# A change to a kernel

A Trainium2 kernel in raw Bass. Each change is traced through the code before it is run; then its result is given, and at the end why.

## The inputs

From the reference program:

~~~python
D_MODEL = 1024
BATCH = 1
SEQ = 256
DEPTH = 2
GRID_W = 64
CTX_LEN = 256
N_MIXERS = 4
Q_BLOCK = 128
ROPE_BASE = 10000.0
EPS = 1e-6
ADA_CHUNKS = 6
RET_HEADS = 4
RET_DK = D_MODEL // RET_HEADS
RET_DV = 2 * RET_DK
RET_CHUNK = 128
DIFF_HEADS = 8
DIFF_DH = D_MODEL // (2 * DIFF_HEADS)
DIFF_DV = 2 * DIFF_DH
NA_HEADS = 16
NA_DH = D_MODEL // NA_HEADS
NA_WIN_H = 8
NA_WIN_W = 16
MLA_HEADS = 16
MLA_Q_RANK = 256
MLA_KV_RANK = 128
MLA_NOPE = 64
MLA_ROPE = 32
MLA_V = 64
MLA_QK = MLA_NOPE + MLA_ROPE
FFN_HIDDEN = -(-8 * D_MODEL // (3 * 256)) * 256
N_MIXERS_2 = 2
D_FF = 4 * D_MODEL
CONV_WIDTH = 31
CONV_DIM = D_MODEL
MLSTM_INNER = 2 * D_MODEL
MLSTM_HEADS = 4
MLSTM_HEAD_DIM = MLSTM_INNER // MLSTM_HEADS
QKV_CONV_WIDTH = 5
CHUNK = 128
N_A = (DEPTH + 1) // 2
N_B = DEPTH // 2
ALPHA = (2 * DEPTH) ** 0.25
BETA = (8 * DEPTH) ** -0.25
LN_EPS = 1e-5
_drawn_inputs = setup_inputs
def setup_inputs(seed=0):
    out = dict(first_inputs(seed))
    for name, value in second_inputs(seed + 1).items():
        if name != "x":
            out[name + "_2"] = value
    return out
def setup_inputs(seed=0):
    import zlib
    import numpy as np
    out = dict(_drawn_inputs(seed))
    spreads = {}
    factors = {'ret_norm_g': 8.0,
     'diff_q_norm_g': 8.0,
     'diff_k_norm_g': 8.0,
     'diff_lambda': 8.0,
     'diff_subln_g': 24.052,
     'ada_b_2': 2.995,
     'conv_b_pw1_2': 8.0,
     'conv_b_dw_2': 8.0,
     'conv_ln_g_2': 35.719,
     'conv_ln_b_2': 41.824,
     'conv_b_pw2_2': 22.635,
     'ml_b_conv_2': 8.0,
     'ml_b_o_2': 26.115,
     'ml_gn_g_2': 28.546,
     'ml_skip_2': 28.586}
    for name, (base, spread) in spreads.items():
        noise = np.random.default_rng([zlib.crc32(name.encode()), seed]).standard_normal(out[name].shape)
        drawn = base * np.exp(spread * noise) if base else spread * noise
        out[name] = __import__('jax').numpy.asarray(drawn.astype(out[name].dtype))
    for name, factor in factors.items():
        out[name] = (out[name] * factor).astype(out[name].dtype)
    return out
~~~

## The kernel

This version passes the check below. Parts that the changes do not touch are left out, as marked.

~~~python
import math
from contextlib import ExitStack
import numpy as np
import concourse.bass as bass
from concourse import mybir
P = 128
D = 1024
LAT = 256
CTX = 256
TOK = LAT + CTX
DC = D // P
GRID_W = 64
RET_HEADS, RET_DK, RET_DV = 4, 256, 512
DIFF_HEADS, DIFF_DH, DIFF_DV = 8, 64, 128
# ... lines 15 to 26 left out
ML_INNER, ML_HEADS, ML_DH, ML_TAPS = 2048, 4, 512, 5
# ... lines 28 to 33 left out
EPS, LN_EPS = 1e-6, 1e-5
ADA_TILES = 48
PHASES = [("ret_qk", 16), ("ret_v", 16), ("ret_g", 16), ("ret_out", 16), ("ffn0_in", 44), ("ffn0_out", 22),
          ("diff_qk", 16), ("diff_v", 8), ("diff_out", 8), ("ffn1_in", 44), ("ffn1_out", 22),
# ... lines 38 to 41 left out
FIRST = {}
_n = 0
for _name, _count in PHASES:
    FIRST[_name] = _n
# ... lines 46 to 65 left out
SLOTS = 4
LOOKAHEAD = SLOTS - 1
ADA_FIRST = 16
ADA_VECTOR = 11
VEC_LAYOUT = [("ret_norm_g", 16), ("diff_q_g", 1), ("diff_k_g", 1), ("subln_g", 1), ("ada_b", 4 * ADA_TILES),
              ("decay", 8), ("b_pw1", 16), ("w_dw", 8 * CONV_W), ("b_dw", 8), ("conv_ln_g", 8),
              ("conv_ln_b", 8), ("b_pw2", 8), ("ln1_g", 16), ("ln1_b", 16), ("ln2_g", 16), ("ln2_b", 16),
# ... lines 73 to 85 stand in the diff
          "xcl_spilled": ("consts_in", 48),
          "sel_in": ("decay_in", 32),
          "mask_in": ("vecs_in", 16),
# ... lines 89 to 97 left out
def program(nc, weights, ada, c_rows_d, x_t, ctx2_t, vecs_d, consts_d, ret_rope_d, ret_decay_d, diff_tab_d, lam_d,
# ... lines 99 to 104 left out
    MUL, ADD, SUB, MAX, MIN = ALU.mult, ALU.add, ALU.subtract, ALU.max, ALU.min
    ctx = ExitStack()
    with ctx:
        base = (nc.sbuf_base + 31) // 32 * 32
        def at(name, shape, offset, dt=F32):
            return nc.alloc_sbuf_tensor_at(name, shape, dt, offset=base + offset)
        K = 1024
# ... lines 112 to 115 left out
        H_AT, ARENA, TMP_AT, CONST_AT = 64 * K, 96 * K, 192 * K, 202 * K
# ... lines 117 to 119 left out
        IDENT = at("ident", [P, P], CONST_AT)
        ONES = at("ones", [P, P], CONST_AT + 512)
# ... lines 122 to 153 left out
        DQ = at("diff_q", [P, 8, LAT], ARENA)
        DK = at("diff_k", [P, 8, TOK], ARENA + 8 * K)
        DV = at("diff_v", [P, 4, 1024], ARENA + 24 * K)
        DO = at("diff_o", [P, 16, DIFF_DV], ARENA + 40 * K)
        DOHI = at("diff_o_hi", [P, 8, LAT], ARENA + 48 * K, F32R)
        DOLO = at("diff_o_lo", [P, 8, LAT], ARENA + 56 * K, F32R)
# ... lines 160 to 174 stand in the diff
        CLO = at("conv_in_lo", [P, CONV_RING, CONV_IN], ARENA + 18 * K, F32R)
        CZ = at("conv_z", [P, 8, TOK], ARENA + 32 * K)
        CACC = at("conv_acc", [P, 4, TOK], ARENA + 48 * K)
# ... lines 178 to 181 left out
        def conv_rows(T, p, first, n=GRID_W):
# ... lines 183 to 198 left out
        MH = at("ml_h", [P, 2, 2048], ARENA + 32 * K)
# ... lines 200 to 228 left out
        PS = [ctx.enter_context(nc.psum_tensor(f"bank{i}", [P, 512], F32)) for i in range(8)]
        sems = {}
        def S(name):
            held = SHARED[name][0] if name in SHARED else name
            if held not in sems:
                sems[held] = ctx.enter_context(nc.semaphore(held))
            return sems[held]
        def N(name, n):
            return (SHARED[name][1] if name in SHARED else 0) + n
        raw_full = [S(f"raw_full{s}") for s in range(SLOTS)]
        ada_full = [S(f"ada_full{s}") for s in range(2)]
        def vec(name, c=0, n=1):
            return VECS[:, VEC[name] + c:VEC[name] + c + n]
# ... lines 242 to 264 left out
        def bank_ready(eng, ph, o, group=0):
# ... lines 266 to 268 left out
            else:
                eng.wait_ge(S("tile_done"), FIRST[ph] + COUNT[ph] // groups * (group + 1))
# ... lines 271 to 277 left out
        DO_TURNS = ((4, (0,)), (5, (1,)), (6, (2, 3)), (7, (4, 5)), (4, (6, 7)))
        block = ctx.enter_context(nc.Block())
        @block.sync
        def _(sp):
# ... lines 282 to 318 left out
            sp.wait_ge(S("silu_c_done"), 3)
# ... lines 320 to 323 left out
            sp.wait_ge(S("ret_y_done"), 16)
# ... lines 325 to 334 left out
            sp.wait_ge(S("tile_done"), FIRST["ffn0_out"])
# ... lines 336 to 357 left out
        def _(pool):
# ... lines 359 to 375 left out
            pool.wait_ge(S("tile_done"), FIRST["ret_g"] + COUNT["ret_g"])
            pool.dma_start(RET_MASK[:, :, :], ret_decay_d[:, 2:4, :]).then_inc(S("mask_in"), 16)
            pool.wait_ge(S("tile_done"), FIRST["ffn0_out"] + COUNT["ffn0_out"])
# ... lines 379 to 381 left out
            for u in range(16):
                dst = DK[:, u, 0:LAT] if u < 8 else DQ[:, u - 8, :]
# ... lines 384 to 386 left out
                pool.tensor_tensor(dst, dst, DRT[:, u % 2, :], ADD).then_inc(S("dqk_rope"), 1)
            pool.wait_ge(S("h_lo_done"), 3 * DC)
            pool.dma_start(X[:, :, LAT:TOK], ctx2_t).then_inc(S("x_in"), 16)
            pool.wait_ge(S("tile_done"), FIRST["ffn1_out"] + COUNT["ffn1_out"])
# ... lines 391 to 417 left out
            pool.wait_ge(S("tile_done"), FIRST["ml_q"] + COUNT["ml_q"])
# ... lines 419 to 440 left out
        def _(pe):
            mm = nc.tensor.matmul
# ... lines 443 to 448 left out
            def gemm_rows(ph, T, m, free, body=8, granted=0, upd0=None):
# ... lines 450 to 452 left out
                def tile(t, i, s):
                    slot, bank = (g0 + s) % SLOTS, s % 8
# ... lines 455 to 461 left out
                    last.then_inc(S("tile_done"), 1)
# ... lines 463 to 467 left out
                for k in range(DC):
                    pe.wait_ge(S("h_lo_done"), m * DC + k + 1)
                    for s in range(LOOKAHEAD):
                        last = split_mm(PS[s][:, 0:T], w((g0 + s) % SLOTS, k * P, P),
                                        (HHI[:, k, 0:T], HLO[:, k, 0:T]), k == 0, k == DC - 1)
                        if k == DC - 1:
                            last.then_inc(S("tile_done"), 1)
# ... lines 475 to 483 left out
            def gemm_cols(ph, T, hi, lo, ready, ready_base, bank_left=None):
                g0, n = FIRST[ph], COUNT[ph]
                for k in range(n):
# ... lines 487 to 496 left out
                    last.then_inc(S("tile_done"), 1)
            def gemm_tokens(ph, group, n_k, hi, lo, n_t, bank0, first_wait):
                g0 = FIRST[ph] + group * n_k
                for k in range(n_k):
# ... lines 501 to 511 left out
                    last.then_inc(S("tile_done"), 1)
# ... lines 513 to 524 left out
            pe.wait_ge(S("silu_c_done"), 1)
            for n in range(ADA_VECTOR, ADA_FIRST):
                pe.wait_ge(S(f"ada_first{n // 4}"), 16 * 4)
                col = 2 * (n - ADA_VECTOR)
# ... lines 529 to 545 left out
            def ret_scores(h, b):
# ... lines 547 to 554 left out
                last.then_inc(S("score_done"), 1)
            def ret_values(h, t):
# ... lines 557 to 561 left out
                for n, (a, v) in enumerate(keys):
                    last = mm(PS[3 + t][:, :], ATT[:, a, i0:i0 + P], RV[:, v, 512 * h:512 * (h + 1)],
                              start=n == 0, stop=n == len(keys) - 1)
                last.then_inc(S("ret_o_done"), 1)
            def ret_turn(h, t):
                pe.wait_ge(S("on_done"), 4 * h + t + 1)
                if h or t:
                    pe.wait_ge(S("ret_y_done"), 4 * h + t)
                for f in range(4):
                    last = nc.tensor.transpose(PS[7][:, f * P:(f + 1) * P], ON[:, t % 2, f * P:(f + 1) * P], IDENT[:, :])
                last.then_inc(S("on_t_done"), 1)
# ... lines 573 to 586 left out
            def ret_bank_left(o):
                if o == 7:
                    pe.wait_ge(S("ret_y_done"), 16)
            gemm_cols("ret_out", TOK, YHI, YLO, "ret_y_lo_done", 0, ret_bank_left)
# ... lines 591 to 598 left out
                gemm_cols(f"ffn{layer}_out", T, fhi, flo, "f_lo_done", FFN_C * layer)
            ffn(0, TOK, 1, 1, 8, ["ffn0_a_free", "ffn0_g_free"])
            pe.wait_ge(S("x_upd"), 16 - DC + 1)
# ... lines 602 to 608 stand in the diff
                    for k in range(DC):
                        pe.wait_ge(S("h_lo_done"), 2 * DC + k + 1)
                        for a in range(LOOKAHEAD):
                            last = split_mm(PS[a][:, :], w((g0 + a) % SLOTS, k * P, P), (HHI[:, k, :], HLO[:, k, :]),
                                            k == 0, k == DC - 1)
                            if k == DC - 1:
                                last.then_inc(S("tile_done"), 1)
                elif LOOKAHEAD <= t < 16:
# ... lines 617 to 619 left out
                    if t >= 4:
                        pe.wait_ge(S("dqk_raw"), t - 3)
                    for k in range(DC):
# ... lines 623 to 650 stand in the diff
            pe.wait_ge(S("v_free"), 24)
            pe.wait_ge(S("dqk_rope"), 16)
            for u in range(16 + 3):
                if u < 16:
# ... lines 655 to 657 left out
                    for m in range(2):
                        part = slice(64 * m, 64 * (m + 1))
                        mm(PS[2 * (u % 2) + m][:, :], DQ[part, h, t * P:(t + 1) * P], DK[part, h, :],
                           start=True, stop=True).then_inc(S("d_score"), 1)
                a = u - 2
                if 0 <= a < 16:
# ... lines 664 to 666 left out
                    for c in range(4):
                        last = nc.tensor.transpose(PS[4 + a % 2][:, c * P:(c + 1) * P],
                                                   DP[:, a % 2, c * P:(c + 1) * P], IDENT[:, :])
                    last.then_inc(S("d_tr"), 1)
                b = u - 3
                if 0 <= b < 16:
# ... lines 673 to 676 left out
                    for c in range(4):
                        last = mm(PS[6 + h % 2][:, t * P:(t + 1) * P], DPT[:, b % 2, c * P:(c + 1) * P],
                                  DV[:, c, h * P:(h + 1) * P], start=c == 0, stop=c == 3)
                    last.then_inc(S("d_pv"), 1)
            def do_turn(i):
                bank, heads = DO_TURNS[i]
                if i == 4:
                    pe.wait_ge(S("do_lo_done"), 1)
                for h in heads:
                    pe.wait_ge(S("d_scaled"), h + 1)
                    for t in range(2):
                        a = h % len(heads) * LAT + t * P
                        last = nc.tensor.transpose(PS[bank][:, a:a + P], DO[:, 2 * h + t, :], IDENT[:, :])
                last.then_inc(S("d_turned"), 1)
            def do_out(k, banks):
                slot = (FIRST["diff_out"] + k) % SLOTS
                pe.wait_ge(S("w_lo_done"), FIRST["diff_out"] + k + 1)
# ... lines 694 to 699 left out
                if banks[-1] == DC - 1:
                    last.then_inc(S("tile_done"), 1)
# ... lines 702 to 719 left out
            def pw1_tile(t):
                pe.wait_ge(S("w_lo_done"), FIRST["pw1"] + t + 1)
# ... lines 722 to 726 left out
                last.then_inc(S("tile_done"), 1)
            def conv_taps(p):
                pe.wait_ge(S("conv_diag_done"), p + 1)
                pe.wait_ge(S("cin_lo_done"), N("cin_lo_done", p + 1))
# ... lines 731 to 744 left out
            for s in range(LOOKAHEAD):
                pe.wait_ge(S("w_lo_done"), FIRST["pw1"] + s + 1)
            for k in range(DC):
                pe.wait_ge(S("h_lo_done"), 4 * DC + k + 1)
                for s in range(LOOKAHEAD):
                    last = split_mm(PS[pw1_bank(s)][:, :], w((FIRST["pw1"] + s) % SLOTS, k * P, P),
                                    (HHI[:, k, :], HLO[:, k, :]), k == 0, k == DC - 1)
                    if k == DC - 1:
                        last.then_inc(S("tile_done"), 1)
# ... lines 754 to 794 left out
            for k in range(DC):
                pe.wait_ge(S("h_lo_done"), 6 * DC + k + 1)
                for s in range(LOOKAHEAD):
                    last = split_mm(PS[s][:, :], w((g0 + s) % SLOTS, k * P, P), (HHI[:, k, :], HLO[:, k, :]),
                                    k == 0, k == DC - 1)
                    if k == DC - 1:
                        last.then_inc(S("tile_done"), 1)
            pe.wait_ge(S("wg_lo_done"), N("wg_lo_done", 1))
            for n in range(LOOKAHEAD, COUNT["up"]):
# ... lines 804 to 806 left out
                if kind == "g":
                    jc, ih = t // 2, t % 2
                    for half in range(2):
                        bank = PS[4 + 2 * ih + half]
# ... lines 811 to 823 left out
                last.then_inc(S("tile_done"), 1)
            for grp in range(2):
                def mv_free(b, grp=grp):
# ... lines 827 to 830 left out
                    elif not grp and b < 6:
                        pe.wait_ge(S("g_copied_dve"), N("g_copied_dve", b - 3))
                    elif not grp:
                        pe.wait_ge(S("g_copied_act"), N("g_copied_act", b - 5))
# ... lines 835 to 880 left out
                    last.then_inc(S("tile_done"), 1)
# ... lines 882 to 904 left out
                    last.then_inc(S("tile_done"), 1)
# ... lines 906 to 928 left out
            pe.wait_ge(S("sel_in"), N("sel_in", 16))
# ... lines 930 to 976 left out
        def _(act):
            def f(out, in_, func, **kw):
                return nc.scalar.activation(out, in_, func, **kw)
            own = Chain(act, S("act_own"))
            def hi(n, slot, first=False):
                act.wait_ge(raw_full[slot], raw_full_value(n, slot))
                if not first:
                    act.wait_ge(S("tile_done"), n - LOOKAHEAD)
                f(WHI[:, slot, :], RAW[:, slot, :], ACT.Copy).then_inc(S("w_hi_done"), 1)
            def hi_ahead(ph, t, s):
                n0 = FIRST[ph] + LOOKAHEAD
                hi(t + n0, (n0 + s) % SLOTS, first=isinstance(t, int) and t + n0 < SLOTS)
            def weights_only(ph):
                tiles(act, COUNT[ph], SLOTS, lambda t, i, s: hi_ahead(ph, t, s))
            def std(q, T, bank, ln=0):
                act.wait_ge(S("sq_used"), DC * (q + 1))
                f(tmp(2, T), PS[bank][:, 0:T], ACT.Sqrt, scale=1.0 / D, bias=vec("eps", ln)).then_inc(S("std_done"), 1)
            def squares(q, T, z, ready, ready_base, bank=0):
                for c in range(DC):
# ... lines 996 to 998 left out
                    f(tmp(3 + c % 2, T), z[:, c, 0:T], ACT.Square).then_inc(S("sq_done"), 1)
# ... lines 1000 to 1011 left out
            def log_sigmoid(q, a, e, u, l, weights=None):
# ... lines 1013 to 1015 left out
                f(e, a, ACT.Exp, scale=-1.0).then_inc(S("ls_exp"), 1)
# ... lines 1017 to 1022 left out
            f(vec("c_cols", 0, 2 * DC), vec("c_cols", 0, 2 * DC), ACT.Silu).then_inc(S("silu_c_done"), 1)
            f(C_ROWS[:, 0:2, :], C_ROWS[:, 0:2, :], ACT.Silu).then_inc(S("silu_c_done"), 1)
            act.wait_ge(S("x_in"), 16)
            for c in range(DC):
                if c >= 2:
                    act.wait_ge(S("sq_used"), c - 1)
                f(tmp(3 + c % 2), X[:, c, :], ACT.Square).then_inc(S("sq_done"), 1)
# ... lines 1030 to 1034 left out
            f(C_ROWS[:, 2:4, :], C_ROWS[:, 2:4, :], ACT.Silu).then_inc(S("silu_c_done"), 1)
            for t in range(16):
                hi_ahead("ret_qk", t, t)
                act.wait_ge(S("qk_lat"), t + 1)
                f(QK[:, t, LAT:TOK], PS[t % 8][:, LAT:TOK], ACT.Copy).then_inc(S("qk_free"), 1)
# ... lines 1040 to 1047 left out
            def ret_gate(t, i, s):
                hi_ahead("ret_g", t, s)
                act.wait_ge(S("tile_done"), t + (FIRST["ret_g"] + 1))
                f(RG[:, t, :], PS[s % 8][:, :], ACT.Silu).then_inc(S("rg_free"), 1)
            tiles(act, 16, 8, ret_gate)
            def ret_exps(h):
                if h:
                    act.wait_ge(S("decay_used"), h)
                for n, col in enumerate((h, 4 + h, h, 4 + h)):
                    last = f(RET_EXP[:, n, :], tmp(n), ACT.Exp, scale=LG[:, col:col + 1])
                last.then_inc(S("decay_exp"), 1)
            act.wait_ge(S("log_gamma_done"), 1)
            act.wait_ge(S("decay_in"), 32)
            ret_exps(0)
            for h in range(RET_HEADS):
                if h + 1 < RET_HEADS:
                    ret_exps(h + 1)
                else:
                    act.wait_ge(S("score_done"), 3 * RET_HEADS)
                for t in range(4):
# ... lines 1068 to 1070 left out
                    f(RSTAT[:, st + 9:st + 10], RSTAT[:, st + 8:st + 9], ACT.Sqrt).then_inc(S("ret_std"), 1)
                    act.wait_ge(S("ret_nmr"), n + 1)
                    if n >= 2:
                        act.wait_ge(S("on_t_done"), n - 1)
                    f(ON[:, t % 2, :], PS[3 + t][:, :], ACT.Identity, scale=RSTAT[:, st + 10:st + 11],
                      bias=RSTAT[:, st + 11:st + 12]).then_inc(S("on_done"), 1)
                    if h == RET_HEADS - 1:
                        if t == 0:
                            act.wait_ge(S("ret_y_done"), 12)
                        for c in range(3 * t, 3 * t + 3):
                            f(YHI[:, c, :], RG[:, c, :], ACT.Copy).then_inc(S("ret_y_hi_done"), 1)
            act.wait_ge(S("ret_y_done"), 16)
            for c in range(12, 16):
                f(YHI[:, c, :], RG[:, c, :], ACT.Copy).then_inc(S("ret_y_hi_done"), 1)
            weights_only("ret_out")
            def ffn(layer, T, q, m, x0):
# ... lines 1087 to 1090 left out
                def tile(t, i, s):
                    hi_ahead(ph, t, s)
                    p = i * 4 + s // 2
                    if s % 2 == 0:
                        act.wait_ge(S("tile_done"), t + (FIRST[ph] + 1))
                        act.wait_ge(S(f"ffn{layer}_g_free"), p + 3)
                        f(tmp(3 + s // 2 % 2, T), PS[s][:, 0:T], ACT.Silu).then_inc(S(f"ffn{layer}_a_free"), 1)
                    else:
                        act.wait_ge(S(f"ffn{layer}_g_free"), p + 5)
                        f(fhi[:, p, 0:T], tmp(s // 2 % 2, T), ACT.Copy).then_inc(S("f_hi_done"), 1)
                tiles(act, COUNT[ph], 8, tile)
                weights_only(f"ffn{layer}_out")
# ... lines 1103 to 1124 stand in the diff
                bank_ready(act, "diff_v", b)
# ... lines 1126 to 1140 stand in the diff
                a = u - 2
                if 0 <= a < 16:
                    act.wait_ge(S("d_tr"), a + 1)
                    if a >= 2:
                        act.wait_ge(S("d_pv"), a - 1)
                    f(DPT[:, a % 2, :], PS[4 + a % 2][:, :], ACT.Copy).then_inc(S("d_pt"), 1)
                e = u - 4
                if 0 <= e and e % 2:
                    h = e // 2
                    act.wait_ge(S("d_pv"), e + 1)
                    f(DO[:, 2 * h:2 * h + 2, :].rearrange("p t n -> p (t n)"), PS[6 + h % 2][:, 0:LAT], ACT.Copy)\
                        .then_inc(S("d_ocopy"), 1)
# ... lines 1153 to 1159 stand in the diff
            weights_only("diff_out")
            f(WDHI[:, :], vec("w_dw", 0, 8 * CONV_W), ACT.Copy).then_inc(S("conv_w_hi_done"), 1)
            ffn(1, LAT, 3, 3, 16)
            h_hi(4, TOK, shifts(2, 0))
            def conv_diag(p):
                if p >= 2:
                    act.wait_ge(S("conv_pe_done"), p - 1)
                for j in range(PE_TAPS[p]):
                    tap = p * CONV_W + CONV_W - PE_TAPS[p] + j
                    f(CDHI[:, p % 2, j, :], IDENT[:, :], ACT.Copy, scale=vec("w_dw", tap))
                    last = f(CDLO[:, p % 2, j, :], IDENT[:, :], ACT.Copy, scale=WDLO[:, tap:tap + 1])
                last.then_inc(S("conv_diag_done"), 1)
            act.wait_ge(S("conv_w_lo_done"), N("conv_w_lo_done", 1))
            for t in range(16):
                p = t // 2
                hi_ahead("pw1", t, t)
                if t == 0:
                    conv_diag(0)
                if t % 2 == 0:
                    act.wait_ge(S("tile_done"), FIRST["pw1"] + t + 1)
                    if p >= 2:
                        act.wait_ge(S("pw1_a_free"), p - 1)
                    f(tmp(3 + p % 2), PS[3 * (p % 2)][:, :], ACT.Sigmoid, bias=vec("b_pw1", 8 + p))\
                        .then_inc(S("pw1_gate_free"), 1)
                else:
# ... lines 1185 to 1187 left out
                    f(CHI[:, p % CONV_RING, :], CIN[:, p % CONV_RING, :], ACT.Copy).then_inc(S("cin_hi_done"), 1)
# ... lines 1189 to 1191 left out
            for c in range(DC):
# ... lines 1193 to 1195 left out
                own(f(tmp(c % 2), CZ[:, c, :], ACT.Silu, scale=vec("conv_ln_g", c), bias=vec("conv_ln_b", c)))
                f(HHI[:, c, :], tmp(c % 2), ACT.Copy).then_inc(S("cz_hi_done"), 1)
            weights_only("pw2")
            def mlp(j, T, q, m, ln):
# ... lines 1200 to 1202 left out
                for n, (ph, ph_out, done) in enumerate(MLP_PARTS[j]):
                    before = done + 8 * (2 * j + n)
                    def tile(t, i, s):
                        hi_ahead(ph, t, s)
                        act.wait_ge(S("tile_done"), t + (FIRST[ph] + 1))
# ... lines 1208 to 1210 left out
                        f(mhi[:, t, 0:T], tmp(3 + s % 2, T), ACT.Square).then_inc(S("m_hi_done"), 1)
# ... lines 1212 to 1216 left out
            for n in range(COUNT["up"]):
# ... lines 1218 to 1225 left out
                if kind == "x":
                    act.wait_ge(S("tile_done"), FIRST["up"] + n + 1)
                    f(XMHI[:, t, :], PS[t % 4][:, :], ACT.Copy).then_inc(S("up_hi_done"), 1)
                elif kind == "z":
                    act.wait_ge(S("tile_done"), FIRST["up"] + n + 1)
                    f(MZ[:, t, :], PS[t % 4][:, 0:LAT], ACT.Silu).then_inc(S("z_free"), 1)
            for b in range(2):
                f(GSUM[0:32, 1024 + 512 * b:1536 + 512 * b], PS[6 + b][0:32, :], ACT.Copy)\
                    .then_inc(S("g_copied_act"), 1)
# ... lines 1235 to 1241 left out
            for c in range(MLC):
# ... lines 1243 to 1245 left out
                f(tmp(c % 2), PS[1 + c % 2][:, :], ACT.Copy).then_inc(S("vt_done"), 1)
# ... lines 1247 to 1263 left out
            act.wait_ge(S("tile_done"), FIRST["ml_k"])
            for grp in range(2):
                for k in range(0 if grp else -2, MLC):
                    if k >= 0:
                        hi_ahead("ml_k", MLC * grp + k, MLC * grp + k)
                    if grp == 0 and k + 2 < MLC:
                        f(XMHI[:, k + 2, :], XC[:, k + 2, :], ACT.Copy).then_inc(S("xc_hi_done"), 1)
                if grp == 0:
                    act.wait_ge(S("xcl_done"), N("xcl_done", 1))
                    act.wait_ge(S("gate_mm"), 32)
                for o in range(1, DC, 2):
                    bank_ready(act, "ml_k", o, grp)
                    f(MK[:, 8 * grp + o, :], PS[o][:, :], ACT.Copy).then_inc(S("k_done"), 1)
# ... lines 1277 to 1280 left out
            for grp in range(2):
                for k in range(4 if grp == 0 else 0, MLC):
                    hi_ahead("ml_q", MLC * grp + k, MLC * grp + k)
                for o in range(1, DC, 2):
                    bank_ready(act, "ml_q", o, grp)
                    f(MQ[:, 8 * grp + o, :], PS[o][:, 0:LAT], ACT.Copy).then_inc(S("q_done_act"), 1)
            def rb_copies(n0, n1):
                for n in range(n0, n1):
                    act.wait_ge(S("rb_mm"), n + 1)
                    f(X[:, n, LAT:TOK], PS[5 + n % 2][:, 0:LAT], ACT.Copy).then_inc(S("rb_copy"), 1)
            def ml_exps(h, d):
                act.wait_ge(S("ml_arg"), 2 * h + d + 1)
                f(MPT(h, d), MPT(h, d), ACT.Exp).then_inc(S("ml_exp"), 1)
# ... lines 1294 to 1307 left out
            f(GN_VAR, GN_VAR, ACT.Sqrt).then_inc(S("ret_std"), 1)
            act.wait_ge(S("ret_nmr"), 17)
            for h in range(ML_HEADS):
                z = MH[:, 0, 512 * h:512 * (h + 1)]
                f(z, z, ACT.Identity, scale=GN_RSTD[:, h:h + 1], bias=GN_NMR[:, h:h + 1]).then_inc(S("hn_done"), 1)
            for c in range(MLC):
                act.wait_ge(S("ml_y_raw"), c + 1)
                f(MYHI[:, c, :], tmp(c % 4, LAT), ACT.Copy).then_inc(S("ml_y_hi"), 1)
# ... lines 1316 to 1318 left out
        def _(dve):
# ... lines 1320 to 1386 left out
            def layer_norm(ln, q, T, z, sum_bank=0):
                dve.wait_ge(S("ln_sum_done"), ln + 1)
                own(V.tensor_scalar(tmp(2, T), PS[sum_bank][:, 0:T], 1.0 / D, None, MUL))
                for c in range(DC):
                    V.tensor_tensor(z[:, c, 0:T], z[:, c, 0:T], tmp(2, T), SUB).then_inc(S("z_centered"), 1)
# ... lines 1392 to 1416 left out
            dve.wait_ge(S("silu_c_done"), 2)
# ... lines 1418 to 1430 left out
            for t in range(16):
# ... lines 1432 to 1435 left out
                dve.wait_ge(S("tile_done"), FIRST["ret_qk"] + t + 1)
# ... lines 1437 to 1439 left out
                V.tensor_tensor(rot[64:128, :], ps[0:64, 0:LAT], ROPE[0:64, 1, par, :], MUL).then_inc(S("qk_lat"), 1)
# ... lines 1441 to 1452 left out
            dve.sem_inc(S("log_gamma_done"), 1)
# ... lines 1454 to 1460 left out
            dve.wait_ge(S("mask_in"), N("mask_in", 16))
# ... lines 1462 to 1469 left out
            def ret_att(h, b):
                if h:
                    dve.wait_ge(S("ret_o_done"), 4 * h)
                dve.wait_ge(S("score_done"), 3 * h + b + 1)
                V.scalar_tensor_tensor(ATT[:, 2 * b:2 * b + 2, :].rearrange("p a n -> p (a n)"), PS[b][:, :],
                                       RET_DK ** -0.5, DECAY_D[:, h % 2, b % 2, :], MUL, MUL).then_inc(S("att_done"), 1)
            def ret_stats(h, t):
                n, st = 4 * h + t, 16 * (t % 2)
                dve.wait_ge(S("ret_o_done"), n + 1)
# ... lines 1479 to 1488 left out
            def ret_gated(h, t):
                dve.wait_ge(S("on_t_done"), 4 * h + t + 1)
                y = RG[:, 4 * h:4 * h + 4, t * P:(t + 1) * P]
                V.tensor_tensor(y, PS[7][:, :].rearrange("p (f n) -> p f n", f=4), y, MUL).then_inc(S("ret_y_done"), 1)
            def ret_lo(c):
                dve.wait_ge(S("ret_y_hi_done"), c + 1)
                V.tensor_tensor(YLO[:, c, :], RG[:, c, :], YHI[:, c, :].bitcast(F32), SUB)\
                    .then_inc(S("ret_y_lo_done"), 1)
# ... lines 1497 to 1509 left out
            dve.wait_ge(S("ret_y_done"), 12)
# ... lines 1511 to 1515 left out
            dve.wait_ge(S("ret_y_done"), 16)
# ... lines 1517 to 1523 left out
            def ffn(layer, T, q, m, x0):
# ... lines 1525 to 1528 left out
                def tile(t, i, s, t0=0):
# ... lines 1530 to 1532 left out
                    if s % 2:
                        p = i * 4 + (s // 2 + t0 // 2)
                        raw = tmp(s // 2 % 2, T)
                        dve.wait_ge(S("tile_done"), t + (FIRST[ph] + t0 + 1))
# ... lines 1537 to 1540 left out
                        V.tensor_tensor(flo[:, p, 0:T], raw, fhi[:, p, 0:T].bitcast(F32), SUB)\
# ... lines 1542 to 1556 left out
                    weights_only("ffn1_out", 6, 114, AREA_E)
                    dve.wait_ge(S("ada_used"), 120)
                    ada_finish(128, 136)
                residual(f"ffn{layer}_out", T, layer, 5, x0)
# ... lines 1561 to 1594 stand in the diff
                bank_ready(dve, "diff_v", b)
                V.tensor_copy(DV[:, b // 2, 0:512], PS[b][:, :]).then_inc(S("v_free"), 1)
            own(V.tensor_tensor(DLAM[:, 0:64], DLAM[:, 0:64], DLAM[:, 64:128], MUL))
            own(V.tensor_tensor(DLAM[:, 128:192], DLAM[:, 128:192], DLAM[:, 192:256], MUL))
            own(V.reduce_sum(DCOL[:, 2:3], DLAM[:, 0:64], AX.X))
            V.reduce_sum(DCOL[:, 3:4], DLAM[:, 128:192], AX.X).then_inc(S("lam_dot"), 1)
            own(V.tensor_scalar(DCOL[:, 1:2], vec("subln_g"), 1.0 - LAMBDA_INIT, None, MUL))
# ... lines 1602 to 1608 stand in the diff
                        dve.wait_ge(S("d_exp"), 2 * (u - 1))
                    for m in range(2):
# ... lines 1611 to 1617 stand in the diff
                    dve.wait_ge(S("d_exp"), 2 * (a + 1))
                    own(V.reciprocal(D_R1[:, a:a + 1], D_S1[:, a:a + 1]))
                    own(V.scalar_tensor_tensor(D_MIX[:, a:a + 1], D_S0[:, a:a + 1], D_R1[:, a:a + 1], DCOL[:, 0:1],
# ... lines 1621 to 1623 left out
                    V.scalar_tensor_tensor(DP[:, a % 2, :], DE[:, a % 2, 1, :], D_MIX[:, a:a + 1],
                                           DE[:, a % 2, 0, :], MUL, ADD).then_inc(S("d_p"), 1)
                if a == 15:
                    V.scalar_tensor_tensor(D_EPS, D_S0, EPS, D_S0, MUL, MUL)
                e = u - 5
                if 0 <= e and e % 2:
                    h = e // 2
                    dve.wait_ge(S("d_ocopy"), h + 1)
                    for t in range(2):
                        n = 2 * h + t
# ... lines 1634 to 1642 stand in the diff
                    last = V.tensor_scalar(DO[:, n, :], DO[:, n, :], D_RSTD[:, n:n + 1], None, MUL)
                last.then_inc(S("d_scaled"), 1)
            def do_lo(i):
                bank, heads = DO_TURNS[i]
# ... lines 1647 to 1649 left out
                V.scalar_tensor_tensor(DOLO[:, part, :].rearrange("p h n -> p (h n)"), PS[bank][:, 0:n * LAT],
                                       DCOL[:, 1:2], DOHI[:, part, :].rearrange("p h n -> p (h n)").bitcast(F32),
                                       MUL, SUB).then_inc(S("do_lo_done"), n)
# ... lines 1653 to 1663 left out
            dve.wait_ge(S("conv_w_hi_done"), N("conv_w_hi_done", 1))
            V.tensor_tensor(WDLO[:, :], vec("w_dw", 0, 8 * CONV_W), WDHI[:, :].bitcast(F32), SUB)\
# ... lines 1666 to 1671 left out
            def conv_input(p):
# ... lines 1673 to 1676 left out
                V.scalar_tensor_tensor(rows[:, :, CONV_PAD:CONV_PAD + GRID_W], a, vec("b_pw1", p), g, ADD, MUL)
                V.scalar_tensor_tensor(rows[:, CONV_ROWS:CONV_ALL - 1, CONV_PAD + GRID_W:CONV_PITCH],
                                       a[:, CONV_ROWS + 1:CONV_ALL, 0:CONV_PAD], vec("b_pw1", p),
                                       g[:, CONV_ROWS + 1:CONV_ALL, 0:CONV_PAD], ADD, MUL)
                V.scalar_tensor_tensor(rows[:, CONV_ROWS + 1:CONV_ALL, 0:CONV_PAD],
                                       a[:, CONV_ROWS:CONV_ALL - 1, edge:GRID_W], vec("b_pw1", p),
# ... lines 1683 to 1685 left out
            def conv_lo(p):
                dve.wait_ge(S("cin_hi_done"), N("cin_hi_done", p + 1))
                V.tensor_tensor(CLO[:, p % CONV_RING, :], CIN[:, p % CONV_RING, :],
                                CHI[:, p % CONV_RING, :].bitcast(F32), SUB).then_inc(S("cin_lo_done"), 1)
            for t in range(16):
# ... lines 1691 to 1694 left out
                dve.wait_ge(S("tile_done"), FIRST["pw1"] + t + 1)
# ... lines 1696 to 1800 left out
            for n in range(COUNT["up"]):
                kind, t = UP[n]
                lo_ahead("up", n, n)
                if n == 0:
                    dve.wait_ge(S("wg_hi_done"), N("wg_hi_done", 1))
# ... lines 1806 to 1809 left out
                    last.then_inc(S("wg_lo_done"), 1)
# ... lines 1811 to 1816 left out
            dve.wait_ge(S("tile_done"), FIRST["up"] + COUNT["up"])
            for b in range(2):
                V.tensor_copy(GSUM[0:32, 512 * b:512 * (b + 1)], PS[4 + b][0:32, :]).then_inc(S("g_copied_dve"), 1)
# ... lines 1820 to 1932 left out
            def ml_args(h):
                if h >= 2:
                    dve.wait_ge(S("ml_num"), 4 * (h - 1))
                for d in range(2):
                    dve.wait_ge(S("rb_copy"), 2 * h + d + 1)
                    for j in range(4):
                        col = (d * 6 + j) * 4 + h
# ... lines 1940 to 1954 left out
            def ml_out(h):
# ... lines 1956 to 1964 left out
                for d in range(2):
                    for t in range(2):
                        n = 2 * d + t
                        dst = MH[:, t, 512 * h:512 * (h + 1)] if d == 0 else MO2[:, t, 1, :]
# ... lines 1969 to 2018 left out
def _rope_angles(quarter):
# ... lines 2020 to 2022 left out
    col = (pos % GRID_W).astype(np.float32)
    return row[None, :] * inv[:, None], col[None, :] * inv[:, None]
def _constants():
# ... lines 2026 to 2040 left out
    row, col = _rope_angles(DIFF_DH // 4)
# ... lines 2042 to 2050 left out
    sel = np.zeros((36, ML_HEADS * P), f32)
# ... lines 2052 to 2068 left out
def kernel(**inputs):
# ... lines 2070 to 2107 left out
    named = {
        "c_cols": np.stack([a["c"][0].reshape(DC, P).T, a["c_ctx"].reshape(DC, P).T], axis=2).reshape(P, 2 * DC),
        "ret_norm_g": _chunks(a["ret_norm_g"][0]),
        "diff_q_g": np.tile(a["diff_q_norm_g"][0], 2)[:, None],
        "diff_k_g": np.tile(a["diff_k_norm_g"][0], 2)[:, None],
# ... lines 2113 to 2134 left out
    consts, ret_rope, ret_decay, diff_tab, sel = _constants()
# ... lines 2136 to 2150 left out
~~~

## The check

Each version is built for the chip and then run in the instruction-level simulator with its race detector on. The run must end, and the outputs must be finite and agree with the reference within bounds. A version can fail by a data race, a semaphore race, a deadlock, NaN or inf, wrong values, a read of memory that it has not written, or a refusal by the build. The simulator fills memory that was never written with NaN and refuses most reads of bytes that still belong to an earlier tile.

## Change 1, to the kernel above

~~~diff
--- before.py
+++ after.py
@@ -73,13 +73,22 @@
               ("ml_b_conv", 16), ("ml_w_conv", 16 * ML_TAPS), ("gn_g", 16), ("skip", 16), ("b_gate", 1), ("gate_sel", 2 * 36),
               ("c_cols", 2 * DC), ("eps", 2)]
 SHARED = {"conv_w_hi_done": ("decay_exp", RET_HEADS),
+          "dk_rows": ("score_done", 12),
+          "dk_spread": ("on_t_done", 16),
+          "d_turned": ("ret_o_done", 16),
+          "dk_hi": ("ret_y_hi_done", 16),
+          "dk_lo": ("ret_y_lo_done", 16),
+          "dk_rstd": ("log_gamma_done", 1),
+          "dk_sel": ("qk_lat", 16),
+          "d_ssq": ("ret_y_done", 16),
+          "d_std": ("silu_c_done", 3),
           "conv_w_lo_done": ("decay_used", RET_HEADS),
           "cin_hi_done": ("on_done", 4 * RET_HEADS),
           "cin_lo_done": ("att_done", 3 * RET_HEADS),
           "wg_hi_done": ("dqk_sq", 16),
-          "wg_lo_done": ("dqk_var", 16),
-          "g_copied_dve": ("dqk_norm", 16),
-          "g_copied_act": ("dqk_std", 16),
+          "wg_lo_done": ("dqk_var", 2),
+          "g_copied_dve": ("dqk_norm", 8),
+          "g_copied_act": ("dqk_std", 2),
           "g_turned": ("dqk_stat", 16),
           "g_added": ("dqk_sin", 16),
           "xcl_done": ("rg_scaled", 16),
@@ -160,15 +169,17 @@
         DTAB = at("diff_tab", [P, 768], ARENA + 64 * K)
         D_COS, D_SIN = DTAB[:, 0:LAT], DTAB[:, LAT:2 * LAT]
         D_BLOCK, D_ROT = DTAB[:, 512:640], DTAB[:, 640:768]
-        DRAWB = at("diff_raw", [P, 4, TOK], ARENA + 68 * K)
+        DSEL = at("diff_sel", [16, 16, 64], ARENA + 68 * K, F32R)
+        DKHI = at("diff_k_hi", [16, TOK], ARENA + 72 * K, F32R)
+        DKLO = at("diff_k_lo", [16, TOK], ARENA + 74 * K, F32R)
         DSQ = at("diff_sq", [P, 2, TOK], ARENA + 76 * K)
-        DRST = at("diff_rst", [P, 2, TOK], ARENA + 80 * K)
         DRT = at("diff_rt", [P, 2, LAT], ARENA + 84 * K)
         DE = at("diff_e", [P, 2, 2, TOK], ARENA + 68 * K)
         DP = at("diff_p", [P, 2, TOK], ARENA + 76 * K)
         DPT = at("diff_pt", [P, 2, TOK], ARENA + 80 * K)
         DLAM = at("diff_lam", [P, 256], ARENA + 86 * K)
-        DCOL = at("diff_col", [P, 192], ARENA + 88 * K)
+        DCOL = at("diff_col", [P, 256], ARENA + 88 * K)
+        D_QR, D_KR = DCOL[:, 160:192], DCOL[:, 192:256]
         D_S0, D_S1, D_R1, D_MIX, D_SSQ, D_EPS, D_VAR, D_RSTD = (DCOL[:, 32 + 16 * i:48 + 16 * i] for i in range(8))
         CIN = at("conv_in", [P, CONV_RING, CONV_IN], ARENA)
         CHI = at("conv_in_hi", [P, CONV_RING, CONV_IN], ARENA + 9 * K, F32R)
@@ -602,7 +613,16 @@
             square_sums(2, TOK, 0)
             pe.wait_ge(S("std_done"), 3)
             g0 = FIRST["diff_qk"]
-            for t in range(16 + 3):
+            def dk_spread(h):
+                if h:
+                    pe.wait_ge(S("dqk_norm"), h)
+                else:
+                    pe.wait_ge(S("dk_sel"), N("dk_sel", 16))
+                    pe.wait_ge(S("dk_lo"), N("dk_lo", 1))
+                sel = DSEL[:, 2 * h:2 * h + 2, :].rearrange("p m n -> p (m n)")
+                mm(PS[4][:, :], sel, DKHI[:, :], start=True, stop=False)
+                mm(PS[4][:, :], sel, DKLO[:, :], start=False, stop=True).then_inc(S("dk_spread"), 1)
+            for t in range(16 + 2):
                 if t == 0:
                     for a in range(LOOKAHEAD):
                         pe.wait_ge(S("w_lo_done"), g0 + a + 1)
@@ -623,28 +643,40 @@
                         last = split_mm(PS[t % 4][:, 0:T], w(slot, k * P, P), (HHI[:, k, 0:T], HLO[:, k, 0:T]),
                                         k == 0, k == DC - 1)
                     last.then_inc(S("tile_done"), 1)
+                if 11 <= t < 15:
+                    dk_spread(2 * (t - 11))
                 u = t - 1
                 if u == 0:
                     pe.wait_ge(S("diff_tab_in"), 32)
                 if 0 <= u < 16:
-                    T = TOK if u < 8 else LAT
+                    bank, n, c = (4, 4, u) if u < 8 else (5, 2, u - 8)
                     pe.wait_ge(S("dqk_sq"), u + 1)
-                    if u >= 2:
-                        pe.wait_ge(S("dqk_var"), u - 1)
-                    mm(PS[4 + u % 2][:, 0:T], D_BLOCK, DSQ[:, u % 2, 0:T], start=True, stop=True)\
-                        .then_inc(S("dqk_stat"), 1)
-                u = t - 3
+                    for b in range(n):
+                        last = mm(PS[bank][:, 16 * b + 2 * c:16 * b + 2 * c + 2], DSQ[:, u % 2, b * P:(b + 1) * P],
+                                  D_BLOCK[:, 0:P:DIFF_DH], start=True, stop=True)
+                    last.then_inc(S("dqk_stat"), 1)
+                u = t - 2
                 if 0 <= u < 16:
-                    pe.wait_ge(S("dqk_norm"), u + 1)
+                    pe.wait_ge(S("dqk_raw"), u + 1)
                     if u >= 2:
                         pe.wait_ge(S("dqk_sin"), u - 1)
                     src = DK[:, u, 0:LAT] if u < 8 else DQ[:, u - 8, :]
                     mm(PS[6 + u % 2][:, 0:LAT], D_ROT, src, start=True, stop=True).then_inc(S("dqk_rot"), 1)
+                if t == 10:
+                    pe.wait_ge(S("dk_rstd"), N("dk_rstd", 1))
+                    for b in range(4):
+                        last = mm(PS[4][0:16, b * P:(b + 1) * P], D_KR[:, 16 * b:16 * b + 16], IDENT[:, :],
+                                  start=True, stop=True)
+                    last.then_inc(S("dk_rows"), 1)
+                if 11 <= t < 15:
+                    dk_spread(2 * (t - 11) + 1)
             def dv_free(b):
                 if b < 4:
                     pe.wait_ge(S("dqk_raw"), 12 + b + 1)
-                elif b < 6:
-                    pe.wait_ge(S("dqk_var"), 14 + b - 4 + 1)
+                elif b == 4:
+                    pe.wait_ge(S("dqk_norm"), 8)
+                elif b == 5:
+                    pe.wait_ge(S("dqk_var"), 2)
                 else:
                     pe.wait_ge(S("dqk_sin"), 14 + b - 6 + 1)
             gemm_tokens("diff_v", 0, 8, HHI, HLO, 4, 0, dv_free)
@@ -1103,22 +1135,24 @@
             ffn(0, TOK, 1, 1, 0)
             squares(2, TOK, X, "x_upd", 8)
             h_hi(2, TOK, shifts(1, 0))
-            for t in range(16 + 3):
-                if t < 16:
-                    T = TOK if t < 8 else LAT
-                    hi_ahead("diff_qk", t, t)
-                    act.wait_ge(S("tile_done"), FIRST["diff_qk"] + t + 1)
-                    if t >= 2:
-                        act.wait_ge(S("dqk_stat"), t - 1)
-                    f(DSQ[:, t % 2, 0:T], PS[t % 4][:, 0:T], ACT.Square).then_inc(S("dqk_sq"), 1)
-                    if t >= 4:
-                        act.wait_ge(S("dqk_norm"), t - 3)
-                    f(DRAWB[:, t % 4, 0:T], PS[t % 4][:, 0:T], ACT.Copy).then_inc(S("dqk_raw"), 1)
-                u = t - 1
-                if 0 <= u < 16:
-                    T = TOK if u < 8 else LAT
-                    act.wait_ge(S("dqk_var"), u + 1)
-                    f(DRST[:, u % 2, 0:T], DRST[:, u % 2, 0:T], ACT.Sqrt).then_inc(S("dqk_std"), 1)
+            for t in range(16):
+                T = TOK if t < 8 else LAT
+                hi_ahead("diff_qk", t, t)
+                act.wait_ge(S("tile_done"), FIRST["diff_qk"] + t + 1)
+                if t >= 2:
+                    act.wait_ge(S("dqk_stat"), t - 1)
+                f(DSQ[:, t % 2, 0:T], PS[t % 4][:, 0:T], ACT.Square).then_inc(S("dqk_sq"), 1)
+                dst = DK[:, t, :] if t < 8 else DQ[:, t - 8, :]
+                f(dst, PS[t % 4][:, 0:T], ACT.Copy, scale=vec("diff_k_g" if t < 8 else "diff_q_g"))\
+                    .then_inc(S("dqk_raw"), 1)
+                if t == 8:
+                    act.wait_ge(S("dqk_var"), 1)
+                    f(D_KR, D_KR, ACT.Sqrt).then_inc(S("dqk_std"), 1)
+                if t == 10:
+                    act.wait_ge(S("dk_rows"), N("dk_rows", 1))
+                    f(DKHI[:, :], PS[4][0:16, :], ACT.Copy).then_inc(S("dk_hi"), 1)
+            act.wait_ge(S("dqk_var"), 2)
+            f(D_QR, D_QR, ACT.Sqrt).then_inc(S("dqk_std"), 1)
             for k in range(8):
                 hi_ahead("diff_v", k, k)
             for b in range(1, 8, 2):
@@ -1126,15 +1160,15 @@
                 f(DV[:, b // 2, 512:1024], PS[b][:, :], ACT.Copy).then_inc(S("v_free"), 1)
             act.wait_ge(S("lam_dot"), 1)
             f(DCOL[:, 2:4], DCOL[:, 2:4], ACT.Exp).then_inc(S("lam_exp"), 1)
-            scale = DIFF_DH ** -0.5
             for u in range(16 + 4):
                 if u < 16:
                     for m in range(2):
                         col = 4 + 2 * (u % 2) + m
+                        q = 16 * (u % 2) + 2 * (u // 2) + m
                         act.wait_ge(S("d_max"), 2 * u + m + 1)
                         if m == 0 and u >= 2:
                             act.wait_ge(S("d_p"), u - 1)
-                        f(DE[:, u % 2, m, :], PS[2 * (u % 2) + m][:, :], ACT.Exp, scale=scale,
+                        f(DE[:, u % 2, m, :], PS[2 * (u % 2) + m][:, :], ACT.Exp, scale=D_QR[:, q:q + 1],
                           bias=DCOL[:, col:col + 1], accum_out=(D_S0, D_S1)[m][:, u:u + 1]).then_inc(S("d_exp"), 1)
                 if u == 16:
                     f(CELL[:, 1:2], ONES[:, 0:1], ACT.Sqrt)
@@ -1153,7 +1187,7 @@
             act.wait_ge(S("d_var"), 1)
             f(D_VAR, D_VAR, ACT.Sqrt).then_inc(S("d_std"), 1)
             for i, (bank, heads) in enumerate(DO_TURNS):
-                act.wait_ge(S("d_turned"), i + 1)
+                act.wait_ge(S("d_turned"), N("d_turned", i + 1))
                 n = len(heads)
                 f(DOHI[:, heads[0]:heads[0] + n, :].rearrange("p h n -> p (h n)"), PS[bank][:, 0:n * LAT], ACT.Copy,
                   scale=DCOL[:, 1:2]).then_inc(S("do_hi_done"), 1)
@@ -1561,34 +1595,40 @@
             ffn(0, TOK, 1, 1, 8)
             inverse_std(2, TOK)
             modulate(2, TOK, *mods(1, 0))
-            for t in range(16 + 3):
+            for t in range(16 + 2):
                 if t < 16:
                     lo_ahead("diff_qk", t, t)
                 if t == 1:
                     dve.wait_ge(S("diff_tab_in"), 32)
-                u = t - 1
-                if 0 <= u < 16:
-                    T = TOK if u < 8 else LAT
-                    dve.wait_ge(S("dqk_stat"), u + 1)
-                    if u >= 2:
-                        dve.wait_ge(S("dqk_norm"), u - 1)
-                    V.tensor_scalar(DRST[:, u % 2, 0:T], PS[4 + u % 2][:, 0:T], 1.0 / DIFF_DH, EPS, MUL, ADD)\
-                        .then_inc(S("dqk_var"), 1)
+                if 3 <= t < 7:
+                    for n in range(4 * (t - 3), 4 * (t - 2)):
+                        V.tensor_scalar(DSEL[:, n, :], ONES[0:16, 0:64], IDENT[0:16, n:n + 1], None, MUL)\
+                            .then_inc(S("dk_sel"), 1)
                 u = t - 2
-                if 0 <= u < 16:
-                    T = TOK if u < 8 else LAT
-                    dst = DK[:, u, :] if u < 8 else DQ[:, u - 8, :]
-                    dve.wait_ge(S("dqk_std"), u + 1)
-                    own(V.reciprocal(DRST[:, u % 2, 0:T], DRST[:, u % 2, 0:T]))
-                    dve.wait_ge(S("dqk_raw"), u + 1)
-                    V.scalar_tensor_tensor(dst, DRAWB[:, u % 4, 0:T], vec("diff_k_g" if u < 8 else "diff_q_g"),
-                                           DRST[:, u % 2, 0:T], MUL, MUL).then_inc(S("dqk_norm"), 1)
-                u = t - 3
                 if 0 <= u < 16:
                     dve.wait_ge(S("dqk_rot"), u + 1)
                     if u >= 2:
                         dve.wait_ge(S("dqk_rope"), u - 1)
                     V.tensor_tensor(DRT[:, u % 2, :], PS[6 + u % 2][:, 0:LAT], D_SIN, MUL).then_inc(S("dqk_sin"), 1)
+                if t == 8:
+                    dve.wait_ge(S("dqk_stat"), 8)
+                    V.tensor_scalar(D_KR, PS[4][:, 0:64], 1.0 / DIFF_DH, EPS, MUL, ADD).then_inc(S("dqk_var"), 1)
+                if t == 9:
+                    dve.wait_ge(S("dqk_std"), 1)
+                    V.reciprocal(D_KR, D_KR).then_inc(S("dk_rstd"), 1)
+                if t == 11:
+                    dve.wait_ge(S("dk_hi"), N("dk_hi", 1))
+                    V.tensor_tensor(DKLO[:, :], PS[4][0:16, :], DKHI[:, :].bitcast(F32), SUB).then_inc(S("dk_lo"), 1)
+                if 11 <= t < 15:
+                    dve.wait_ge(S("dqk_rope"), 8)
+                    for h in (2 * (t - 11), 2 * (t - 11) + 1):
+                        dve.wait_ge(S("dk_spread"), N("dk_spread", h + 1))
+                        V.tensor_tensor(DK[:, h, :], PS[4][:, :], DK[:, h, :], MUL).then_inc(S("dqk_norm"), 1)
+            dve.wait_ge(S("dqk_stat"), 16)
+            V.tensor_scalar(D_QR, PS[5][:, 0:32], 1.0 / DIFF_DH, EPS, MUL, ADD).then_inc(S("dqk_var"), 1)
+            dve.wait_ge(S("dqk_std"), 2)
+            own(V.reciprocal(D_QR, D_QR))
+            own(V.tensor_scalar(D_QR, D_QR, DIFF_DH ** -0.5, None, MUL))
             for k in range(8):
                 lo_ahead("diff_v", k, k)
             for b in range(0, 8, 2):
@@ -1602,7 +1642,6 @@
             dve.wait_ge(S("lam_exp"), 1)
             own(V.tensor_tensor(DCOL[:, 0:1], DCOL[:, 3:4], DCOL[:, 2:3], SUB))
             own(V.tensor_scalar(DCOL[:, 0:1], DCOL[:, 0:1], -LAMBDA_INIT, None, ADD))
-            scale = DIFF_DH ** -0.5
             for u in range(16 + 5):
                 if u < 16:
                     if u >= 2:
@@ -1611,7 +1650,8 @@
                         col = 4 + 2 * (u % 2) + m
                         dve.wait_ge(S("d_score"), 2 * u + m + 1)
                         own(V.reduce_max(DCOL[:, col + 12:col + 13], PS[2 * (u % 2) + m][:, :], AX.X))
-                        V.tensor_scalar(DCOL[:, col:col + 1], DCOL[:, col + 12:col + 13], -scale, None, MUL)\
+                        q = 16 * (u % 2) + 2 * (u // 2) + m
+                        V.tensor_scalar(DCOL[:, col:col + 1], DCOL[:, col + 12:col + 13], D_QR[:, q:q + 1], -1.0, MUL, MUL)\
                             .then_inc(S("d_max"), 1)
                 a = u - 1
                 if 0 <= a < 16:
@@ -1634,9 +1674,9 @@
                         last = V.scalar_tensor_tensor(TMP[:, n * P:(n + 1) * P], DO[:, n, :], 1.0, DO[:, n, :], MUL, MUL,
                                                       accum_out=D_SSQ[:, n:n + 1])
                     last.then_inc(S("d_ssq"), 1)
-            dve.wait_ge(S("d_ssq"), 8)
+            dve.wait_ge(S("d_ssq"), N("d_ssq", 8))
             V.scalar_tensor_tensor(D_VAR, D_SSQ, 1.0 / DIFF_DV, D_EPS, MUL, ADD).then_inc(S("d_var"), 1)
-            dve.wait_ge(S("d_std"), 1)
+            dve.wait_ge(S("d_std"), N("d_std", 1))
             own(V.reciprocal(D_RSTD, D_VAR))
             def do_scale(h):
                 for n in (2 * h, 2 * h + 1):
~~~

### Trace

1. The hunks in order.
- SHARED: nine new aliases (`dk_rows`, `dk_spread`, `d_turned`, `dk_hi`, `dk_lo`, `dk_rstd`, `dk_sel`, `d_ssq`, `d_std`); new bases for `wg_lo_done` (2), `g_copied_dve` (8), `g_copied_act` (2).
- Buffers: `DRAWB` and `DRST` go; `DSEL`, `DKHI`, `DKLO` come at ARENA+68K, 72K, 74K; `DCOL` grows to 256 columns, with `D_QR` and `D_KR` in it.
- PE: loop of 18 trips; statistics into narrow columns of banks 4 and 5; rotation at lag 2; `dk_rows` at t=10; two `dk_spread` calls per trip for t=11..14; new `dv_free`.
- ACT: writes `DK`/`DQ` directly, two `Sqrt` calls, `DKHI` at t=10; the softmax scale comes from `D_QR`.
- ACT tail: `d_turned` wait through `N`.
- DVE: loop of 18 trips with `DSEL`, sine product, `D_KR`, `DKLO` and key scaling; then `D_QR`.
- DVE attention: the maximum is scaled by `D_QR`; waits on `d_ssq` and `d_std` through `N`.

2. Bases. Do the re-based names match the new counts? `dqk_var` rises at t=8 and after the loop: 2. `dqk_norm` rises for h=0..7: 8. `dqk_std` rises twice. `dqk_stat`, `dqk_sin` and `dqk_sq` still rise 16 times. These agree with the table.

3. Do the aliases have one incrementing engine each? `score_done`, `on_t_done` and `ret_o_done` rise on PE, as do their aliases. `ret_y_hi_done` and `silu_c_done` rise on ACT, with `dk_hi` and `d_std`. `ret_y_lo_done`, `qk_lat`, `ret_y_done` and `log_gamma_done` rise on DVE, with their aliases. The old totals are 12, 16, 16, 16, 3, 16, 16, 16 and 1, equal to the bases. No printed wait mixes two producers.

4. Space. `DSEL` is 16·64·4 = 4096 bytes and ends at 72K. `DKHI` and `DKLO` take 2048 bytes each and end at 76K, where `DSQ` starts. `DE` covers 68K to 76K, but ACT writes it only after `d_max`, which follows `d_score`, which PE issues after the spreads and after `v_free` 24. `DCOL` ends at 89K; the printed diff buffers have no neighbour there.

5. Layout. The statistic matmul takes `DSQ[:, u % 2, b*P:(b+1)*P]` as stationary, so output partitions are tokens, and columns 16b+2c+m hold block b, head c, half m. K fills 64 columns, Q fills 32. The product with `IDENT` gives row 2c+m and column token in `PS[4][0:16, :]`. `DSEL` row k, group n is 1 where k=n, so `dk_spread(h)` gives rstd of row 2h+m on partitions 64m..64m+63. For u=2h+t the query column 16*(u%2)+2*(u//2)+m names block t, head h, half m. All agree.

6. Does delaying the key norm change the numbers? The gain is applied before rotation, and rstd is one number per token and half-head. If `D_ROT` stays inside a half-head, the scale commutes with RoPE. For queries the positive scale moves into the exponent, and the bias is minus the raw maximum times the same scale. The algebra holds.

7. Operands. The spread multiplies F32R by F32R with contraction 16 on partitions 0..15. The Trainium skill's page "PSUM — Partial Sum Buffer" says a start flag clears has-written bits over a whole bank, not data. The four row matmuls and the narrow statistics each start and finish alone, so cleared bits lose nothing. The hi/lo pair in `dk_spread` is consecutive. DVE reads one PSUM tensor and one SBUF tensor in the key scaling, which is allowed.

8. Bank 4 hand-over. DVE reads `PS[4][:, 0:64]` after `dqk_stat` 8, reached by PE at t=8 with u=7. From u=8 the statistics use bank 5. PE rewrites bank 4 at t=10 only after `dk_rstd` at 1+1=2, which follows that read through `dqk_var`, `dqk_std` and the reciprocal. ACT reads bank 4 after `dk_rows` 13. No conflict here.

9. The loops by hand, first and middle trips. PE t=2 issues rotation u=0 after `dqk_raw` 1; DVE t=2 waits `dqk_rot` 1. PE t=8 issues u=6, and DVE t=8 waits `dqk_rot` 7, then `dqk_stat` 8, and raises `dqk_var` to 1. ACT t=8 has already issued its hi half of tile 11 before waiting for `dqk_var`, so DVE's `lo_ahead` is served. DVE t=9 waits `dqk_rot` 8, from PE t=9, then `dqk_std` 1, and raises `dk_rstd` to 2.

10. Trip 10. PE issues tile 10, statistic u=9, rotation u=8 (`dqk_rot` becomes 9), passes `dk_rstd` 2 and raises `dk_rows` to 13. DVE t=10 waits `dqk_rot` 9 and passes. ACT t=10 passes `dk_rows` and raises `dk_hi` to 17. Nothing closes a cycle yet.

11. Trip 11: who moves first? PE does tile 11, then at once:
`if 11 <= t < 15: dk_spread(2 * (t - 11))`.
With h=0 this waits `dk_sel` 32 (16 rises on DVE trips 3..6, met) and `pe.wait_ge(S("dk_lo"), N("dk_lo", 1))`, value 17. The base is 16, so the single new rise at DVE t=11 is needed.
DVE at t=11 has `u = t - 2` = 9 first:
`dve.wait_ge(S("dqk_rot"), u + 1)`, value 10.
Only after it come `if t == 11:` and the `DKLO` subtraction with `.then_inc(S("dk_lo"), 1)`.

12. Can `dqk_rot` be 10 already? Its only increment is PE's rotation matmul, one per trip from t=2. Trips 2..10 give u=0..8, nine rises. The tenth is u=9 in PE's trip 11, which stands after `dk_spread(0)` in PE's program. So PE waits for DVE's `dk_lo`, and DVE waits for PE's tenth `dqk_rot`.

13. Can either engine step past its wait? Each wait sits in that engine's own instruction stream, and no other engine raises either value. By the Trainium skill's page "TensorE: Matmul & The Clock Gate", only weight loads are pulled ahead while matmuls start in program order; a rotation behind an unmet wait is not reached. ACT goes on: its trips 11 and beyond soon need `dqk_stat` 10, which is u=9 and already issued at PE t=10, then `dqk_stat` 11 at t=12, which PE never reaches. ACT stops too. The cycle does not depend on timing.

14. The rest, briefly. Within t=11..14 the second spread waits `dqk_norm` of an odd h, served by DVE's first scaling in the same trip. `dqk_rope` 8 before scaling orders the RoPE writes ahead. Pool's lines between `dst = ...` and the add are left out; the cycle needs none of them. `dv_free` at b=4 and b=5 waits for `dqk_norm` 8 and `dqk_var` 2, which match the readers of banks 4 and 5.

15. Weighing. Layout, algebra, aliases and bank hand-overs hold as printed. The one fault is certain on every schedule: at trip 11 PE holds rotation u=9 behind `dk_lo`, while DVE holds `dk_lo` behind that rotation. No race or value fault was found before this point, so the forecast is a deadlock in the `diff_qk` phase.

Verdict before the run: it deadlocks (chance of passing: 3 in 100).

### Result

The version deadlocked.

~~~text
DeadlockException: Deadlock detected!
simulate(): machine quiescent with 18 timeline(s) still parked — deadlock:
  Core 0: DVE waits for PE, PE waits for DVE.
  The program has branches, so an instruction said to be still to come may never run.
  Core 0: DVE is stuck at I-22741 (EventSemaphore, just before kernel.py:1612): dqk_rot (Sem133) is 9 and must be >= 10. PE I-6021 (Matmult, kernel.py:664) would add 1, but comes 5 instructions after I-6014, where PE is stuck; 6 more instructions would add to it.
  Core 0: PE is stuck at I-6014 (Matmult, kernel.py:623): ret_y_lo_done (Sem172) is 16 and must be >= 17. DVE I-22744 (TensorTensor, kernel.py:1621) would add 1, but comes 2 instructions after I-22741, where DVE is stuck.
  Core 0: ACT is stuck at I-18170 (EventSemaphore, just before kernel.py:1011): tile_done (Sem120) is 142 and must be >= 143. PE I-6050 (Matmult, kernel.py:457) would add 1, but comes 32 instructions after I-6014, where PE is stuck; 437 more instructions would add to it.
  Core 0: PL is stuck at I-1994 
~~~

## Trying a fix

Steps 11 and 12 found it: DVE's dqk_rot (Sem133) is 9 of 10, while PE's ret_y_lo_done (Sem172), which holds dk_lo, is 16 of 17. DVE must supply DKLO before that rotation wait; this keeps PE's early spread. The message is cut at PL.

~~~diff
--- before.py
+++ after.py
@@ -1605,4 +1605,7 @@
                         V.tensor_scalar(DSEL[:, n, :], ONES[0:16, 0:64], IDENT[0:16, n:n + 1], None, MUL)\
                             .then_inc(S("dk_sel"), 1)
+                if t == 11:
+                    dve.wait_ge(S("dk_hi"), N("dk_hi", 1))
+                    V.tensor_tensor(DKLO[:, :], PS[4][0:16, :], DKHI[:, :].bitcast(F32), SUB).then_inc(S("dk_lo"), 1)
                 u = t - 2
                 if 0 <= u < 16:
@@ -1617,7 +1620,4 @@
                     dve.wait_ge(S("dqk_std"), 1)
                     V.reciprocal(D_KR, D_KR).then_inc(S("dk_rstd"), 1)
-                if t == 11:
-                    dve.wait_ge(S("dk_hi"), N("dk_hi", 1))
-                    V.tensor_tensor(DKLO[:, :], PS[4][0:16, :], DKHI[:, :].bitcast(F32), SUB).then_inc(S("dk_lo"), 1)
                 if 11 <= t < 15:
                     dve.wait_ge(S("dqk_rope"), 8)
~~~

The moved subtraction needs only dk_hi 17, which ACT raises in trip 10 after dk_rows 13. PE then issues dk_spread(0) and rotation u=9, and DVE meets dqk_rot 10. In trips 12 to 14 the first spread waits dqk_norm 2, 4 and 6 from the trip before, so no cycle returns. Counts and space stay the same. The remaining risk is a fault that the deadlock hid, likely in left-out Pool waits or neighbours of DCOL. Chance of passing: 82 in 100.

The patched version passed the check.

The run confirms that the version no longer deadlocks and passes the whole check; the patched version was not run on a chip. The patch cures the fault and keeps every part of the change: only DVE's order in trip 11 differs, with the sine product for u = 9 now behind the `dk_hi` wait. The try's "must" is too strong: by the printed waits, placing PE's `dk_spread(2 * (t - 11))` after the rotation would break the same cycle.

## Why change 1 failed

The rule comes from the code: each engine takes its own stream in order, so two waits close a cycle when each awaited increment stands behind the other engine's wait.

Before the change, PE's rotation of u = t - 3 waited for `dqk_norm`, which DVE had raised in its trip t - 1, ahead of that trip's rotation wait.

A chip would hang too: the cycle depends on no timing, and the Trainium skill's page "Debugging Trainium Hangs" names unsatisfiable waits as a cause.

The trace in hindsight. Steps 11 and 12 decided it, and both of their counts hold.

Step 13 is right that ACT stops in its trip 12, but it names the wrong wait, `dqk_stat` 11. ACT meets `tile_done` first. `FIRST["diff_qk"]` is 4·16 + 44 + 22 = 130; PE finished tile 11, giving 142, and ACT's trip 12 needs 130 + 12 + 1 = 143, as the message says.

The pass of the patched version supports steps 2 to 8 on aliases, space, layout and bank 4. Step 6 assumed that `D_ROT` stays inside a half-head, and step 14 left Pool's lines open; the passing run answers both for the simulator.

To carry over. When a change adds a cross-engine handshake to interleaved per-trip loops, write the engines' waits and increments in program order, from the trip where it starts, and follow each unmet wait to the increment that it needs and to the waits in front of that increment. The chain must not come back to its start, in one trip or across trips. One awaited increment may stand behind the other engine's wait: in the patched version the tenth `dqk_rot` still stands behind PE's wait for `dk_lo`, but `dk_lo` no longer stands behind DVE's wait for `dqk_rot`.
